# A change to a kernel

A Trainium2 kernel in raw Bass. Each change is traced through the code before it is run; then its result is given, and at the end why.

## The inputs

From the reference program:

~~~python
D_MODEL = 1024
BATCH = 1
SEQ = 256
DEPTH = 2
MIX_WIDTH = D_MODEL
GMLP_WIDTH = MIX_WIDTH // 2
N_GMLP_HEADS = 8
GMLP_HEAD_DIM = GMLP_WIDTH // N_GMLP_HEADS
CHUNK = 128
DIFF_WIDTH = MIX_WIDTH - GMLP_WIDTH
N_DIFF_HEADS = 4
DIFF_V_DIM = DIFF_WIDTH // N_DIFF_HEADS
DIFF_HEAD_DIM = DIFF_V_DIM // 2
BLOCK_Q = 128
IN_WIDTH = 2 * GMLP_WIDTH + 3 * DIFF_WIDTH
D_FF = ((8 * D_MODEL // 3 + 127) // 128) * 128
N_EXPERTS = 8
TOP_K = 2
D_FF_EXPERT = D_FF
N_DENSE = (DEPTH + 1) // 2
N_MOE = DEPTH // 2
N_MOD = 6
EPS = 1e-6
kernel_name = "hybrid_gmlp_diffattn_moe_adaln"
_drawn_inputs = setup_inputs
def setup_inputs(seed: int = 0) -> dict:
    key = jax.random.key(seed)
    ks = jax.random.split(key, 32)
    f32 = jnp.float32
    nrm = lambda k, shape, s: jax.random.normal(k, shape, f32) * s
    D = D_MODEL
    return {
        "x": nrm(ks[0], (BATCH, SEQ, D), 1.0),
        "c": nrm(ks[1], (BATCH, D), 1.0),
        "w_ada": nrm(ks[2], (DEPTH, D, N_MOD * D), 0.5 * D ** -0.5),
        "b_ada": nrm(ks[3], (DEPTH, N_MOD * D), 0.02),
        "norm1_g": 1.0 + nrm(ks[4], (DEPTH, D), 0.02),
        "norm2_g": 1.0 + nrm(ks[5], (DEPTH, D), 0.02),
        "w_in": nrm(ks[6], (DEPTH, D, IN_WIDTH), D ** -0.5),
        "w_out": nrm(ks[7], (DEPTH, MIX_WIDTH, D), MIX_WIDTH ** -0.5),
        "gmlp_vnorm_g": 1.0 + nrm(ks[8], (DEPTH, GMLP_WIDTH), 0.02),
        "gmlp_ws": nrm(ks[9], (DEPTH, N_GMLP_HEADS, CHUNK, CHUNK), CHUNK ** -0.5),
        "gmlp_bs": 1.0 + nrm(ks[10], (DEPTH, N_GMLP_HEADS, CHUNK), 0.1),
        "lam_q1": nrm(ks[11], (DEPTH, DIFF_HEAD_DIM), 0.1),
        "lam_k1": nrm(ks[12], (DEPTH, DIFF_HEAD_DIM), 0.1),
        "lam_q2": nrm(ks[13], (DEPTH, DIFF_HEAD_DIM), 0.1),
        "lam_k2": nrm(ks[14], (DEPTH, DIFF_HEAD_DIM), 0.1),
        "diff_subln_g": 1.0 + nrm(ks[15], (DEPTH, DIFF_V_DIM), 0.02),
        "ffn_w_gate": nrm(ks[16], (N_DENSE, D, D_FF), D ** -0.5),
        "ffn_w_up": nrm(ks[17], (N_DENSE, D, D_FF), D ** -0.5),
        "ffn_w_down": nrm(ks[18], (N_DENSE, D_FF, D), D_FF ** -0.5),
        "w_router": nrm(ks[19], (N_MOE, D, N_EXPERTS), D ** -0.5),
        "moe_w_gate": nrm(ks[20], (N_MOE, N_EXPERTS, D, D_FF_EXPERT), D ** -0.5),
        "moe_w_up": nrm(ks[21], (N_MOE, N_EXPERTS, D, D_FF_EXPERT), D ** -0.5),
        "moe_w_down": nrm(ks[22], (N_MOE, N_EXPERTS, D_FF_EXPERT, D), D_FF_EXPERT ** -0.5),
        "final_g": 1.0 + nrm(ks[23], (D,), 0.02),
    }
def setup_inputs(seed=0):
    import zlib
    import numpy as np
    out = dict(_drawn_inputs(seed))
    spreads = {}
    factors = {'norm1_g': 7.039,
     'norm2_g': 3.762,
     'gmlp_vnorm_g': 8.0,
     'lam_q1': 4.446,
     'lam_k1': 4.929,
     'lam_q2': 6.103,
     'lam_k2': 5.383,
     'diff_subln_g': 25.076,
     'final_g': 8.525}
    for name, (base, spread) in spreads.items():
        noise = np.random.default_rng([zlib.crc32(name.encode()), seed]).standard_normal(out[name].shape)
        drawn = base * np.exp(spread * noise) if base else spread * noise
        out[name] = __import__('jax').numpy.asarray(drawn.astype(out[name].dtype))
    for name, factor in factors.items():
        out[name] = (out[name] * factor).astype(out[name].dtype)
    return out
~~~

## The kernel

This version passes the check below. Parts that the changes do not touch are left out, as marked.

~~~python
import math
from contextlib import ExitStack
import numpy as np
import concourse.bass as bass
from concourse import mybir
from concourse.alu_op_type import AluOpType as ALU
ACT = mybir.ActivationFunctionType
AX = mybir.AxisListType
F32 = mybir.dt.float32
F32R = mybir.dt.float32r
I32 = mybir.dt.int32
U32 = mybir.dt.uint32
P = 128
D = 1024
KT = D // P
SEQ = 256
NT = SEQ // P
DEPTH = 2
GW = 512
NG = 8
GD = GW // NG
NH = 4
DV = 128
DH = 64
INW = 2 * GW + 3 * NH * DV
# ... lines 26 to 29 left out
CB = 512
EPS = 1e-6
NEG = -1e30
RING = 11
NB = 3
NB_MOE = 6
CHUNK = 2048
SUB = 1024
MOD_BLOCKS = 12
SPLITS_PER_BLOCK = 6
EXPERT_CHUNKS = 3 * NBLK
EXPERT_SPLITS = SPLITS_PER_BLOCK * NBLK
SILU_AFTER = [None, 1] + [0] * (NBLK - 2)
# ... lines 43 to 51 stand in the diff
def chunk_stream():
    s = [("ada", 0, j, half) for j in FIRST_ADA for half in range(2)]
    for layer in range(DEPTH):
        for j in range(INW // CB):
            for half in range(2):
# ... lines 57 to 67 stand in the diff
                    s += [("gate", 0, b, 0), ("up", 0, b, 0)]
                if BESIDE_FFN[b]:
                    s.append(("ada", *BESIDE_FFN[b], 0))
                if b >= 1:
                    s.append(("down", 0, b - 1, 0))
                if BESIDE_FFN[b]:
                    s.append(("ada", *BESIDE_FFN[b], 1))
    return s
def expert_chunks():
    s = []
# ... lines 78 to 83 left out
def trunk(nc, t, out):
    STREAM = chunk_stream()
    WHERE = {c: n for n, c in enumerate(STREAM)}
    ADA = [(c[1], c[2]) for c in STREAM if c[0] == "ada" and c[3] == 0]
# ... lines 88 to 91 left out
    S_OUT = [0, 0]
    S_IN[0] = 0
    S_OUT[0] = S_IN[0] + 4 * (INW // CB)
    S_FFN = S_OUT[0] + 4 * (D // CB)
    S_IN[1] = S_FFN + EXPERT_SPLITS
    S_OUT[1] = S_IN[1] + 4 * (INW // CB)
    S_MOE = S_OUT[1] + 4 * (D // CB)
# ... lines 99 to 104 left out
    with ctx:
# ... lines 106 to 115 left out
        raw = sb("raw", [P, RING, CHUNK])
        w_hi = sb("w_hi", [P, NB, SUB], F32R)
        w_lo = sb("w_lo", [P, NB, SUB], F32R)
        mod = sb("mod", [P, 6, D])
        at_mod = at[0] - 6 * D * 4
        x = sb("x", [P, NT, D])
        gain = sb("gain", [P, D])
# ... lines 123 to 125 left out
        before = sb("before", [P, P])
# ... lines 127 to 136 left out
        silu_c = sb("silu_c", [P, KT])
        c_rows = sb("c_rows", [KT, P])
        eps_col = sb("eps_col", [P, 1])
# ... lines 140 to 148 left out
        hT_hi = sb("hT_hi", [P, KT, SEQ], F32R)
        hT_lo = sb("hT_lo", [P, KT, SEQ], F32R)
# ... lines 151 to 156 left out
        gstat = sb("gstat", [P, 4 * NG * NT])
# ... lines 158 to 172 left out
        y_scaled = sb("y_scaled", [P, 2, CB], offset=zbase + NT * D * 4)
# ... lines 174 to 220 left out
        def hi_of(s):
            if s < S_MOE:
                return w_hi[:, s % NB, :]
            b = (s - S_MOE) % NB_MOE
            return more_hi[:, b, :] if b < NB else w_hi[:, (s - NB_MOE) % NB, :]
        def lo_of(s):
            if s < S_MOE:
                return w_lo[:, s % NB, :]
            b = (s - S_MOE) % NB_MOE
            if b < NB:
                return more_lo[:, b, :] if b < 2 else more_lo2[:, :]
            return w_lo[:, (s - NB_MOE) % NB, :]
        bank = [ctx.enter_context(nc.psum_tensor(f"bank{i}", [P, 512], F32)) for i in range(8)]
# ... lines 234 to 243 left out
        chunk_in = [sem(f"chunk_in{i}") for i in range(RING)]
        hi_done = sem("hi_done")
        split_done = sem("split_done")
        split_used = sem("split_used")
# ... lines 248 to 277 left out
        tr_lo = sem("tr_lo")
# ... lines 279 to 289 left out
        ua_done = sem("ua_done")
# ... lines 291 to 294 left out
        exp_done = sem("exp_done")
        a_done = sem("a_done")
        at_mm = sem("at_mm")
# ... lines 298 to 305 left out
        ob_done = sem("ob_done")
# ... lines 307 to 388 left out
        def taken(n, q):
            return 2 * n + q + 1
# ... lines 391 to 399 left out
        def _(sp):
# ... lines 401 to 405 left out
            for n, c in enumerate(STREAM):
                if n >= RING:
                    ahead = n + 1 if c[0] == "gate" else n
                    sp.wait_ge(split_done, freed(ahead - RING, STREAM[ahead - RING][0]))
# ... lines 410 to 418 left out
            def load_expert(e, turn):
                for j, (kind, b) in enumerate(EXPERT):
# ... lines 421 to 423 left out
                    sp.wait_ge(split_done, turn * EXPERT_SPLITS + freed(ahead - RING, past))
# ... lines 425 to 440 left out
        def _(pool):
# ... lines 442 to 445 left out
            pool.memset(eps_col[:, :], EPS).then_inc(pool_step, 1)
# ... lines 447 to 467 left out
            def bias(first, last):
                for i in range(first, last):
                    layer, j = ADA[i]
                    row = MOD_BLOCKS * layer + j
                    if i:
                        pool.wait_ge(bias_used, i)
                    pool.tensor_scalar(ada_bias[:, :], b_rows[:, :], ident[:, row:row + 1], 0.0, ALU.mult, ALU.add)\
                        .then_inc(bias_in, 1)
            def shift_h(i, dst, piece, quarters=(0, 2)):
                for n in quarters:
                    a, half = BY_HALF[n]
                    pool.wait_ge(h_scaled, 4 * i + n + 1)
                    cols = slice(CB * half, CB * half + CB)
                    pool.tensor_tensor(dst[:, a, cols], dst[:, a, cols], mod[:, piece, cols], ALU.add).then_inc(h_done, 1)
# ... lines 482 to 494 left out
            def v_scaled(layer):
                pool.wait_ge(vrstd_done, layer + 1)
                pool.wait_ge(vgain_in, 16 * (layer + 1))
                for a in range(NT):
                    va = z[:, a, GW:2 * GW]
                    vg = va.rearrange("p (g n) -> p g n", g=NG)
                    pool.tensor_tensor(vg, vg, gstat[:, NG * a:NG * a + NG].unsqueeze(2).to_broadcast([P, NG, GD]),
# ... lines 502 to 510 left out
            pool.wait_ge(consts, 1)
            pool.wait_ge(rows_in, 16)
            bias(0, 1)
            for i, name in enumerate(("lam_q1", "lam_k1", "lam_q2", "lam_k2")):
                broadcast(lam_rows[:, i, :, :], t[name].rearrange("l n -> (l n)"), lam_in)
            load_mixer(0)
            pool.dma_start(w_route[:, :, :], t["w_router"][0].rearrange("(k p) e -> p k e", p=P)).then_inc(route_in, 16)
            bias(1, 4)
            shift_h(0, h_tok, SH1, (0,))
            bias(4, 5)
            shift_h(0, h_tok, SH1, (2,))
            load_gain(1)
            load_vgain(0)
            bias(5, 6)
            v_squares(0)
            bias(6, 8)
            v_scaled(0)
            bias(8, 10)
            add_to_x(0, BY_HALF, y_scaled)
            shift_h(1, h_tok, SH2)
            load_gain(2)
            bias(10, 14)
            load_mixer(1)
            bias(14, 18)
            load_gain(3)
            bias(18, 20)
            add_to_x(1, BY_TILE, y_scaled)
            shift_h(2, h_tok, SH1)
            load_vgain(1)
            bias(20, 21)
            v_squares(1)
            bias(21, 23)
            v_scaled(1)
            bias(23, 24)
            add_to_x(2, BY_HALF, y_scaled)
# ... lines 546 to 551 left out
        def _(act):
# ... lines 553 to 557 left out
            def split_hi(s, src, like, base=0):
                buffers = NB if s < S_MOE else NB_MOE
                if s >= NB:
                    act.wait_ge(split_used, base + (s - buffers + 1))
                act.activation(like(hi_of(s)), src, ACT.Copy).then_inc(hi_done, 1)
            def flat(ap):
# ... lines 564 to 566 left out
            def wait_chunk(kind, n, base=0):
                slot, count = slot_count(kind, n)
                act.wait_ge(chunk_in[slot], base + count)
            def std_of_rows(i, junk):
                order = BY_HALF if i % 2 else BY_TILE
                for n, (a, half) in enumerate(order):
# ... lines 573 to 576 left out
                    cols = slice(CB * half, CB * half + CB)
                    then(act.activation(junk[:, a, cols], x[:, a, cols], ACT.Square, accum_out=ssq[:, half, a:a + 1]))
                    if half == 0:
                        then(act.activation(mean0[:, a:a + 1], ssq[:, 0, a:a + 1], ACT.Identity,
                                            bias=eps_col[:, 0:1], scale=1.0 / D))
                    else:
                        act.activation(std[:, a:a + 1], ssq[:, 1, a:a + 1], ACT.Sqrt, bias=mean0[:, a:a + 1],
                                       scale=1.0 / D).then_inc(std_done, 1)
            def transposed_hi(dst, i, half):
                for a in range(NT):
                    act.wait_ge(tr_mm, 4 * i + 2 * half + a + 1)
                    act.activation(dst[:, 4 * half:4 * half + 4, P * a:P * a + P],
                                   tr_bank(i, half, a)[:, :].rearrange("p (k n) -> p k n", k=4),
                                   ACT.Copy).then_inc(tr_hi, 1)
            ada_no = [4]
            def modulation_hi():
                i = ada_no[0]
                ada_no[0] += 1
                act.wait_ge(split_done, taken(WHERE[("ada", *ADA[i], 1)], 1))
                act.wait_ge(ada_mm, i)
                act.activation(ada_hi[:, :], ada_acc[:, :], ACT.Copy).then_inc(ada_hi_done, 1)
            def beside(i, piece):
                if piece in (1, 2):
                    transposed_hi(hT_hi, i, piece - 1)
            act.wait_ge(c_mm, 1)
            act.activation(silu_c[:, :], bank[6][:, 0:KT], ACT.Silu).then_inc(silu_c_done, 1)
# ... lines 603 to 606 left out
            for layer in range(DEPTH):
                std_of_rows(2 * layer, h_tok)
                def z_block(j):
                    act.wait_ge(split_used, S_IN[layer] + 4 * (j + 1))
# ... lines 611 to 615 left out
                for j in range(INW // CB):
                    for half in range(2):
                        n = WHERE[("in", layer, j, half)]
                        wait_chunk("in", n)
                        for q in range(2):
                            split_hi(S_IN[layer] + 4 * j + 2 * half + q,
                                     raw[:, n % RING, q * SUB:(q + 1) * SUB], flat)
                            beside(3 * layer, 4 * j + 2 * half + q)
                        if half == 0 and j:
                            if BESIDE_IN[layer][j - 1]:
                                modulation_hi()
                            z_block(j - 1)
                        if half == 0 and j == INW // CB - 1:
                            act.wait_ge(vstat_done, NT * (layer + 1))
                            act.activation(gstat[:, 16:32], gstat[:, 0:16], ACT.Sqrt, bias=eps_col[:, 0:1],
                                           scale=1.0 / GD).then_inc(vstd_done, 1)
                modulation_hi()
                act.wait_ge(split_used, S_IN[layer] + 4 * (INW // CB))
                for a in range(NT):
                    act.wait_ge(qk_mm, 4 * layer + a + 1)
                    act.activation(qT[:, :, P * a:P * a + P], qk_bank(0, a)[:, :].rearrange("p (h n) -> p h n", h=NH),
                                   ACT.Copy).then_inc(qk_out_a, 1)
                z_block(INW // CB - 1)
                if layer == 0:
                    act.wait_ge(lam_dots, 1)
                    act.activation(lam_exp[:, :, :], lam_sum[:, :, :], ACT.Exp).then_inc(lam_exps, 1)
                def exponentials(h):
                    st = hstat[:, h % 2, :]
                    act.wait_ge(negmax, NH * layer + h + 1)
                    for m in range(2):
                        for a in range(NT):
                            cols = slice(0, P) if a == 0 else slice(P, 3 * P)
# ... lines 648 to 659 stand in the diff
                                   ACT.Copy).then_inc(o_out, 1)
                    for a in range(NT):
# ... lines 662 to 681 stand in the diff
                        if b < NBLK:
                            n = WHERE[("gate", 0, b, 0)]
                            wait_chunk("gate", n)
                            wait_chunk("up", n + 1)
                            for q in range(4):
                                split_hi(S_FFN + split_in_block(b, q), gu_raw(n, q), pairs)
                                beside(2, 4 * b + q)
                                if q == 1 and b and BESIDE_FFN[b - 1]:
                                    modulation_hi()
                        if b:
# ... lines 692 to 694 left out
                            n = WHERE[("down", 0, b - 1, 0)]
                            wait_chunk("down", n)
                            for c in range(2):
                                split_hi(S_FFN + down_split(b - 1, c), down_raw(n, c), flat)
                        if b < NBLK:
                            for a in range(NT):
                                if a == 0:
                                    act.wait_ge(gu_mm, b + 1)
                                else:
                                    act.wait_ge(split_used, S_FFN + split_in_block(b, 3) + 1)
# ... lines 705 to 721 left out
            def expert_out_hi(turn):
                act.wait_ge(put_done, turn * 2 + 2)
                act.wait_ge(zero_mm, 1)
                act.wait_ge(split_used, turn * EXPERT_SPLITS + S_MOE)
# ... lines 726 to 732 left out
            act.activation(slot_gate[:, :], eps_col[:, :], ACT.Copy).then_inc(put_done, 1)
            then(act.activation(e2[:, 0, :], eps_col[:, :], ACT.Silu))
            act.wait_ge(rounds_done, 1)
            n_turns = act.value_load(rounds[0:1, 0:1], min_val=NE, max_val=2 * NE)
            with act.Fori(0, n_turns) as i:
                ring = i * (16 * EXPERT_CHUNKS // RING)
                splits = i * EXPERT_SPLITS
                blocks = i * NBLK
                def silu_of(b):
                    act.wait_ge(split_used, splits + (S_MOE + split_in_block(b, 3) + 1))
# ... lines 743 to 746 left out
                def down_hi(b):
                    n = N0 + EWHERE[("down", b)]
                    wait_chunk("down", n, ring)
                    for c in range(2):
                        split_hi(S_MOE + down_split(b, c), down_raw(n, c), flat, splits)
                for b in range(NBLK):
# ... lines 753 to 755 left out
                    for q in range(4):
                        split_hi(S_MOE + split_in_block(b, q), gu_raw(n, q), pairs, splits)
# ... lines 758 to 777 left out
        def _(dve):
# ... lines 779 to 783 left out
            def split_lo(s, count, src, like, splits=0):
                dve.wait_ge(hi_done, splits + (s + 1))
                dve.tensor_tensor(like(lo_of(s)), src, like(hi_of(s).bitcast(F32)),
                                  ALU.subtract).then_inc(split_done, 1)
            def flat(ap):
# ... lines 789 to 794 left out
            def ada_out_block():
# ... lines 796 to 798 left out
                piece, half = divmod(j, 2)
# ... lines 800 to 816 left out
            def ada_half(half, tiles=range(4)):
                i = ada_no[0]
                layer, j = ADA[i]
                acc = ada_acc2[:, :] if i < 4 and i % 2 else ada_acc[:, :]
                start = 2 if i < 4 else 0
                if half == 0 and tiles[0] == start:
                    if 2 <= i <= 4:
                        dve.wait_ge(ada_mm, i - 1)
                    if i > 4:
                        dve.wait_ge(ada_split, i - 4)
                    dve.wait_ge(bias_in, i + 1)
                n = WHERE[("ada", layer, j, half)]
                dve.wait_ge(chunk_in[n % RING], landed(n))
                for q in tiles:
                    k = 4 * half + q
                    first = half == 0 and q == start
                    ins = dve.scalar_tensor_tensor(
                        out=acc, in0=raw[:, n % RING, CB * q:CB * q + CB], scalar=silu_c[:, k:k + 1],
                        in1=ada_bias[:, :] if first else acc, op0=ALU.mult, op1=ALU.add)
                    if first:
                        ins.then_inc(bias_used, 1)
                        dve.wait_ge(bias_used, i + 1)
                    elif q < 3:
                        then(ins)
                    else:
                        ins.then_inc(split_done, 2)
                        dve.wait_ge(split_done, taken(n, 1))
                if half == 1 and tiles[-1] == 3:
                    ada_no[0] += 1
            def modulation_lo():
                i = ada_lo_no[0]
                ada_lo_no[0] += 1
                dve.wait_ge(ada_hi_done, i - 3)
                dve.tensor_tensor(ada_lo[:, :], ada_acc[:, :], ada_hi[:, :].bitcast(F32), ALU.subtract)\
                   .then_inc(ada_split, 1)
            def ada_block():
                ada_half(0)
                ada_half(1)
            def ada_flush():
                while ada_evac[0] < ada_lo_no[0]:
                    ada_out_block()
            def norm(i, a_piece, b_piece, dst, quarters=range(4)):
                order = BY_HALF if a_piece is not None else BY_TILE
                for n in quarters:
# ... lines 861 to 864 left out
                    cols = slice(CB * half, CB * half + CB)
# ... lines 866 to 869 left out
                    if b_piece is not None and n % 2:
                        dve.wait_ge(h_scaled, 4 * i + n + 1)
                        dve.tensor_tensor(dst[:, a, cols], dst[:, a, cols], mod[:, b_piece, cols], ALU.add).then_inc(h_own, 1)
            def transposed_lo(hi, lo, i, half):
                for a in range(NT):
                    dve.wait_ge(tr_hi, 4 * i + 2 * half + a + 1)
                    dve.tensor_tensor(lo[:, 4 * half:4 * half + 4, P * a:P * a + P],
                                      tr_bank(i, half, a)[:, :].rearrange("p (k n) -> p k n", k=4),
                                      hi[:, 4 * half:4 * half + 4, P * a:P * a + P].bitcast(F32),
                                      ALU.subtract).then_inc(tr_lo, 1)
            def beside(i, piece):
                if piece in (0, 1):
                    transposed_lo(hT_hi, hT_lo, i, piece)
# ... lines 883 to 905 left out
            for layer in range(DEPTH):
                dve.wait_ge(ada_out, ada_evac[0])
                norm(2 * layer, SC1, SH1, h_tok, range(4) if layer else range(2, 4))
                for j in range(INW // CB):
                    for half in range(2):
                        n = WHERE[("in", layer, j, half)]
                        for q in range(2):
# ... lines 913 to 915 left out
                            if q == 0 and half == 0 and j and BESIDE_IN[layer][j - 1]:
                                modulation_lo()
                            if BESIDE_IN[layer][j]:
                                ada_half(half, (2 * q, 2 * q + 1))
                        if half == 1:
                            ada_flush()
# ... lines 922 to 939 left out
                        if (j, half) == (3, 1):
                            for a in range(NT):
                                dve.wait_ge(v_step, NT * layer + a + 1)
                                dve.tensor_reduce(gstat[:, NG * a:NG * a + NG],
                                                  z[:, a, 4 * CB:5 * CB].rearrange("p (g n) -> p g n", g=NG),
                                                  axis=AX.X, op=ALU.add).then_inc(vstat_done, 1)
                        if (j, half) == (INW // CB - 1, 0):
                            dve.wait_ge(vstd_done, layer + 1)
                            dve.reciprocal(gstat[:, 0:16], gstat[:, 16:32]).then_inc(vrstd_done, 1)
                modulation_lo()
                ada_flush()
                dve.wait_ge(split_used, S_IN[layer] + 4 * (INW // CB))
                for a in range(NT):
                    dve.wait_ge(qk_mm, 4 * layer + NT + a + 1)
                    dve.tensor_copy(kT[:, :, P * a:P * a + P],
                                    qk_bank(1, a)[:, :].rearrange("p (h n) -> p h n", h=NH)).then_inc(qk_out_v, 1)
                def head_max(h):
                    st = hstat[:, h % 2, :]
                    dve.wait_ge(sc_mm, NH * layer + h + 1)
                    for m in range(2):
                        for a in range(NT):
                            cols = slice(0, P) if a == 0 else slice(P, 3 * P)
                            ins = dve.reduce_max(st[:, 2 * m + a:2 * m + a + 1], score_bank(h, m)[:, cols], AX.X)
                            if m + a == 2:
                                then(ins)
                    dve.tensor_scalar(st[:, 4:8], st[:, 0:4], -DH ** -0.5, None, ALU.mult).then_inc(negmax, 1)
                def head_maps(h):
                    st = hstat[:, h % 2, :]
                    p1, p2 = prob[:, h % 2, 0, :], prob[:, h % 2, 1, :]
                    dve.wait_ge(exp_done, 4 * (NH * layer + h + 1))
                    then(dve.reciprocal(st[:, 12:16], st[:, 8:12]))
                    then(dve.tensor_tensor(st[:, 14:16], st[:, 14:16], lam[:, layer:layer + 1].to_broadcast([P, 2]), ALU.mult))
                    parts = [slice(0, P), slice(P, 3 * P)]
                    for a in range(NT):
                        ins = dve.tensor_scalar(p2[:, parts[a]], p2[:, parts[a]], st[:, 14 + a:15 + a], None, ALU.mult)
                        if a:
                            then(ins)
                    for a in range(NT):
                        ins = dve.scalar_tensor_tensor(out=p1[:, parts[a]], in0=p1[:, parts[a]],
                                                       scalar=st[:, 12 + a:13 + a], in1=p2[:, parts[a]],
                                                       op0=ALU.mult, op1=ALU.subtract)
                    ins.then_inc(a_done, 1)
                if layer == 0:
                    dve.wait_ge(lam_exps, 1)
                    then(dve.tensor_tensor(lam[:, :], lam_exp[:, 0, :], lam_exp[:, 1, :], ALU.subtract))
                    for i in range(DEPTH):
                        then(dve.tensor_scalar(lam[:, i:i + 1], lam[:, i:i + 1], 0.8 - 0.6 * math.exp(-0.3 * i), None, ALU.add))
                head_max(0)
                head_max(1)
                for half in range(2):
                    dve.wait_ge(vm_mm, 2 * layer + half + 1)
                    for g in range(4):
                        gg = 4 * half + g
# ... lines 993 to 1003 stand in the diff
                    for h in range(NH):
# ... lines 1005 to 1027 stand in the diff
                        if b < NBLK:
                            n = WHERE[("gate", 0, b, 0)]
                            for q in range(4):
                                split_lo(S_FFN + split_in_block(b, q), taken(n, q), gu_raw(n, q), pairs)
                                beside(2, 4 * b + q)
                                if q == 1 and b and BESIDE_FFN[b - 1]:
                                    modulation_lo()
                                if q >= 2 and BESIDE_FFN[b]:
                                    ada_half(0, (2 * q - 4, 2 * q - 3))
                        if b:
# ... lines 1038 to 1040 left out
                            n = WHERE[("down", 0, b - 1, 0)]
                            for c in range(2):
                                split_lo(S_FFN + down_split(b - 1, c), taken(n, c), down_raw(n, c), flat)
                                if c == 0 and BESIDE_FFN[b]:
                                    ada_half(1, (0, 1))
# ... lines 1046 to 1050 left out
                        if BESIDE_FFN[b]:
                            ada_half(1, (2, 3) if b else range(4))
                        ada_flush()
                    dve.wait_ge(ada_out, ada_evac[0])
                    scale_updates(1, BY_TILE, lambda a, half: bank[2 * a + half][:, :], G2,
                                  lambda a, half: dve.wait_ge(split_used, S_FFN + EXPERT_SPLITS), y_scaled)
# ... lines 1057 to 1161 left out
        def _(pe):
            def three(dst, a_hi, a_lo, b_hi, b_lo, first, last):
                pe.matmul(dst, a_hi, b_hi, start=first, stop=False)
                pe.matmul(dst, a_lo, b_hi, start=False, stop=False)
                return pe.matmul(dst, a_hi, b_lo, start=False, stop=last)
            ada_no = [4]
            def ada_first(i, half):
# ... lines 1169 to 1172 left out
                pe.wait_ge(chunk_in[n % RING], landed(n))
# ... lines 1174 to 1177 left out
                if half == 1:
                    pe.wait_ge(split_done, taken(n, 1))
                    acc = ada_acc2 if i % 2 else ada_acc
                    pe.matmul(dst, ones_r[:, :].bitcast(F32), acc[:, :], start=False, stop=True).then_inc(ada_mm, 1)
            def ada_sum():
                i = ada_no[0]
                ada_no[0] += 1
                layer, j = ADA[i]
                pe.wait_ge(ada_split, i - 3)
                pe.wait_ge(ada_out, i)
                pe.matmul(bank[7][:, :], ones_r[:, :], ada_hi[:, :], start=True, stop=False)
                pe.matmul(bank[7][:, :], ones_r[:, :], ada_lo[:, :], start=False, stop=True).then_inc(ada_mm, 1)
            def keep_warm(n, b=7):
                for _ in range(n):
                    pe.matmul(bank[b][:, :].rearrange("p (g n) -> p g n", g=4), ones_r[:, :],
                              ones_r[:, :].unsqueeze(1).to_broadcast([P, 4, P]), start=True, stop=True)
            def transposes(i, half, src, ready):
                for a in range(NT):
                    ready(a)
                    for k in range(4):
                        last = pe.transpose(tr_bank(i, half, a)[:, P * k:P * k + P], src(a, 4 * half + k), ident[:, :])
                    last.then_inc(tr_mm, 1)
# ... lines 1200 to 1202 left out
            def qk_transposes(layer):
                pe.wait_ge(z_out, NT * ((INW // CB) * layer + 4))
                for part in range(2):
                    for a in range(NT):
                        for h in range(NH):
                            c0 = 2 * GW + NH * DV * part + DV * h
                            last = pe.transpose(qk_bank(part, a)[:, P * h:P * h + P], z[:, a, c0:c0 + DV], ident[:, :])
                        last.then_inc(qk_mm, 1)
            def project(kind, layer, s0, blocks, evacuated, i, more):
                for j in range(blocks):
                    for sub in range(4):
                        if j == 0 and sub in (0, 2):
                            pe.wait_ge(tr_lo, 4 * i + 2 + sub)
# ... lines 1216 to 1219 left out
                        if kind == "in" and sub == 3 and j and BESIDE_IN[layer][j - 1]:
                            ada_sum()
# ... lines 1222 to 1228 left out
                        pe.wait_ge(split_done, taken(WHERE[(kind, layer, j, sub // 2)], sub % 2))
                        if sub == 0:
                            evacuated(j)
                        for a in range(NT):
                            for kk in range(2):
                                k = 2 * sub + kk
                                cols = slice(CB * kk, CB * kk + CB)
                                last = three(bank[2 * (j % 2) + a][:, :], hT_hi[:, k, P * a:P * a + P],
                                             hT_lo[:, k, P * a:P * a + P], hi_of(s)[:, cols], lo_of(s)[:, cols],
                                             k == 0, k == KT - 1)
                        last.then_inc(split_used, 1)
            pe.wait_ge(consts, 8)
            pe.wait_ge(first_in, 16)
            pe.transpose(bank[6][:, 0:KT], c_rows[:, :], ident[0:KT, 0:KT]).then_inc(c_mm, 1)
# ... lines 1243 to 1248 left out
            for layer in range(DEPTH):
                if layer:
                    keep_warm(WARM_NORM, 6)
# ... lines 1252 to 1255 left out
                project("in", layer, S_IN[layer], INW // CB, z_free, 3 * layer, lambda: h_transposes(3 * layer, 2 * layer, 1))
                ada_sum()
                def scores(h):
                    for a in range(NT):
                        for m in range(2):
                            dst = score_bank(h, m)
                            cols = slice(0, P) if a == 0 else slice(P, 3 * P)
                            rows = slice(DH * m, DH * m + DH)
                            pe.matmul(dst[:, cols], qT[rows, h, P * a:P * a + P], kT[rows, h, 0:P * (a + 1)],
                                      start=(a == 0), stop=False, skip_group_check=True)
                    for a in range(NT):
                        for m in range(2):
                            cols = slice(P * 2 * a, P * 2 * a + P)
                            last = pe.matmul(score_bank(h, m)[:, cols], ident_r[:, :], future[:, :],
                                             start=False, stop=True, skip_group_check=True)
                    last.then_inc(sc_mm, 1)
                pe.wait_ge(qk_out_a, NT * (layer + 1))
                pe.wait_ge(qk_out_v, NT * (layer + 1))
                scores(0)
                pe.wait_ge(z_out, NT * (INW // CB) * (layer + 1))
                scores(1)
                pe.wait_ge(ws_out, 2 * (layer + 1))
                pe.wait_ge(v_done, NT * (layer + 1))
                for half in range(2):
                    for g in range(4):
                        gg = 4 * half + g
# ... lines 1282 to 1297 stand in the diff
                    v0 = 2 * GW + 2 * NH * DV + DV * h
                    dst = FB * (h % 2)
                    pe.matmul(bank[6][:, dst:dst + DV], aT[:, 0:P], z[:, 0, v0:v0 + DV], start=True, stop=True)
# ... lines 1301 to 1319 stand in the diff
                    for b in range(NBLK + 1):
                        for q in range(4):
                            if q == 3 and b and BESIDE_FFN[b - 1]:
                                ada_sum()
                            if b < NBLK:
                                if b == 0 and q in (0, 2):
                                    pe.wait_ge(tr_lo, 4 * 2 + 2 + q)
                                if b == 0 and q == 1:
                                    h_transposes(2, 1, 1)
                                s = S_FFN + split_in_block(b, q)
                                pe.wait_ge(split_done, taken(WHERE[("gate", 0, b, 0)], q))
                                if q == 0 and b:
                                    pe.wait_ge(act_done, NT * b)
                                for a in range(NT):
                                    for kk in range(2):
                                        k = 2 * q + kk
                                        wh = hi_of(s).rearrange("p (g k n) -> p g k n", g=2, k=2)[:, :, kk, :]
                                        wl = lo_of(s).rearrange("p (g k n) -> p g k n", g=2, k=2)[:, :, kk, :]
                                        last = three(bank[4 + a][:, :].rearrange("p (g n) -> p g n", g=2),
                                                     hT_hi[:, k, P * a:P * a + P], hT_lo[:, k, P * a:P * a + P], wh, wl,
                                                     k == 0, k == KT - 1)
                                    if q == 3 and a == 0:
                                        last.then_inc(gu_mm, 1)
                                last.then_inc(split_used, 1)
# ... lines 1344 to 1350 left out
                        if b:
                            pe.wait_ge(fT_lo_done, b)
                            for c in range(2):
                                s = S_FFN + down_split(b - 1, c)
                                pe.wait_ge(split_done, taken(WHERE[("down", 0, b - 1, 0)], c))
                                for a in range(NT):
                                    for half in range(2):
                                        cols = slice(CB * half, CB * half + CB)
                                        last = three(bank[2 * a + half][:, :], fT_hi[:, a, P * c:P * c + P],
                                                     fT_lo[:, a, P * c:P * c + P], hi_of(s)[:, cols], lo_of(s)[:, cols],
                                                     b == 1 and c == 0, b == NBLK and c == 1)
                                last.then_inc(split_used, 1)
# ... lines 1363 to 1371 left out
            for a in range(NT):
                for k in range(KT):
                    last = pe.matmul(bank[4][:, NE * a:NE * a + NE], r_hT[:, k, P * a:P * a + P], w_route[:, k, :],
                                     start=(k == 0), stop=(k == KT - 1))
# ... lines 1376 to 1392 left out
            def scatter(turn):
# ... lines 1394 to 1396 left out
                for half in range(2):
                    cols = slice(CB * half, CB * half + CB)
# ... lines 1399 to 1412 left out
            with pe.Fori(0, n_turns) as i:
# ... lines 1414 to 1417 left out
                for b in range(NBLK + 1):
                    if b == 1:
                        pe.wait_ge(m_add, i * 4 + 5)
                    for q in range(4):
                        if b < NBLK:
                            s = S_MOE + split_in_block(b, q)
                            pe.wait_ge(split_done, splits + taken(N0 + EWHERE[("gate", b)], q))
# ... lines 1425 to 1430 left out
                            last.then_inc(split_used, 1)
# ... lines 1432 to 1449 left out
                    if b:
                        pe.wait_ge(m_tl, blocks + b)
                        for c in range(2):
                            s = S_MOE + down_split(b - 1, c)
                            pe.wait_ge(split_done, splits + taken(N0 + EWHERE[("down", b - 1)], c))
                            for half in range(2):
                                cols = slice(CB * half, CB * half + CB)
# ... lines 1457 to 1459 left out
                            last.then_inc(split_used, 1)
# ... lines 1461 to 1477 left out
~~~

## The check

Each version is built for the chip and then run in the instruction-level simulator with its race detector on. The run must end, and the outputs must be finite and agree with the reference within bounds. A version can fail by a data race, a semaphore race, a deadlock, NaN or inf, wrong values, a read of memory that it has not written, or a refusal by the build. The simulator fills memory that was never written with NaN and refuses most reads of bytes that still belong to an earlier tile.

## Change 1, to the kernel above

~~~diff
--- before.py
+++ after.py
@@ -43,9 +43,8 @@
 BY_HALF = [(0, 0), (1, 0), (0, 1), (1, 1)]
 BY_TILE = [(0, 0), (0, 1), (1, 0), (1, 1)]
 SH1, SC1, G1, SH2, SC2, G2 = range(6)
-BESIDE_IN = [[None, (0, 4), (0, 5), (0, 6), (0, 7)], [None, (1, 7), (1, 8), (1, 9), (1, 10)]]
-BESIDE_MIX = [(0, 8), (1, 11)]
-BESIDE_OUT = [(0, 9), None]
+BESIDE_IN = [[(0, 4), (0, 5), (0, 6), (0, 7), (0, 8)], [None, (1, 7), (1, 8), (1, 9), (1, 10)]]
+BESIDE_OUT = [(0, 9), (1, 11)]
 BESIDE_FFN = [(0, 10), (0, 11), (1, 0), (1, 1), (1, 2), (1, 3), (1, 4), (1, 5), (1, 6), None, None, None]
 FIRST_ADA = [2, 0, 3, 1]
 WARM_HEAD, WARM_MIX, WARM_NORM = 8, 16, 24
@@ -57,11 +56,9 @@
                 s.append(("in", layer, j, half))
                 if BESIDE_IN[layer][j]:
                     s.append(("ada", *BESIDE_IN[layer][j], half))
-        s += [("ada", *BESIDE_MIX[layer], half) for half in range(2)]
-        for j in range(D // CB):
-            s += [("out", layer, j, half) for half in range(2)]
-            if j == 0 and BESIDE_OUT[layer]:
-                s += [("ada", *BESIDE_OUT[layer], half) for half in range(2)]
+        s += [("out", layer, 0, 0), ("out", layer, 1, 0)]
+        for half in range(2):
+            s += [("ada", *BESIDE_OUT[layer], half), ("out", layer, half, 1)]
         if layer == 0:
             for b in range(NBLK + 1):
                 if b < NBLK:
@@ -648,12 +645,10 @@
                             act.activation(prob[:, h % 2, m, cols], score_bank(h, m)[:, cols], ACT.Exp,
                                            bias=st[:, 4 + 2 * m + a:5 + 2 * m + a], scale=DH ** -0.5,
                                            accum_out=st[:, 8 + 2 * m + a:9 + 2 * m + a]).then_inc(exp_done, 1)
-                exponentials(0)
-                for h in range(NH):
-                    if h + 1 < NH:
-                        exponentials(h + 1)
+                def head_out(h):
                     act.wait_ge(at_mm, NH * layer + h + 1)
                     act.activation(aT[:, :], bank[4 + h % 2][:, 0:3 * P], ACT.Copy).then_inc(at_out, 1)
+                def head_sums(h):
                     act.wait_ge(o_mm, NH * layer + h + 1)
                     act.activation(z[:, :, 2 * GW + DV * h:2 * GW + DV * h + DV],
                                    bank[6][:, FB * (h % 2):FB * (h % 2) + FB].rearrange("p (a n) -> p a n", a=NT),
@@ -662,20 +657,36 @@
                         c0 = FB * (h % 2) + DV * a
                         act.activation(vsq[:, DV * a:DV * a + DV], bank[6][:, c0:c0 + DV], ACT.Square,
                                        accum_out=gstat[:, 32 + NH * a + h:33 + NH * a + h]).then_inc(osq_done, 1)
+                def out_hi(piece):
+                    j, half = (piece // 2) % 2, piece // 4
+                    n = WHERE[("out", layer, j, half)]
+                    wait_chunk("out", n)
+                    q = piece % 2
+                    split_hi(S_OUT[layer] + piece, raw[:, n % RING, q * SUB:(q + 1) * SUB], flat)
+                exponentials(0)
+                exponentials(1)
+                head_out(0)
+                exponentials(2)
+                head_sums(0)
+                head_out(1)
+                exponentials(3)
+                head_sums(1)
+                head_out(2)
+                head_sums(2)
+                act.activation(gstat[:, 56:57], eps_col[:, :], ACT.Sqrt)
+                transposed_hi(hT_hi, 3 * layer + 1, 0)
+                out_hi(0)
+                head_out(3)
+                head_sums(3)
                 act.wait_ge(osq_done, NT * NH * (layer + 1))
                 act.activation(gstat[:, 40:48], gstat[:, 32:40], ACT.Sqrt, bias=eps_col[:, 0:1],
                                scale=1.0 / DV).then_inc(ostd_done, 1)
-                modulation_hi()
-                for j in range(D // CB):
-                    for half in range(2):
-                        n = WHERE[("out", layer, j, half)]
-                        wait_chunk("out", n)
-                        for q in range(2):
-                            split_hi(S_OUT[layer] + 4 * j + 2 * half + q,
-                                     raw[:, n % RING, q * SUB:(q + 1) * SUB], flat)
-                            beside(3 * layer + 1, 4 * j + 2 * half + q)
-                if BESIDE_OUT[layer]:
-                    modulation_hi()
+                for piece in range(1, 8):
+                    out_hi(piece)
+                    if piece == 3:
+                        transposed_hi(hT_hi, 3 * layer + 1, 1)
+                    if piece == 6:
+                        modulation_hi()
                 std_of_rows(2 * layer + 1, h_tok if layer == 0 else m_htok)
                 if layer == 0:
                     for b in range(NBLK + 1):
@@ -993,11 +1004,21 @@
                         ug = z[:, :, GD * gg:GD * gg + GD]
                         dve.scalar_tensor_tensor(out=ug, in0=bank[4 + half][:, 2 * GD * g:2 * GD * g + 2 * GD].rearrange("p (a n) -> p a n", a=NT),
                                                  scalar=bsT[:, gg:gg + 1], in1=ug, op0=ALU.add, op1=ALU.mult).then_inc(ua_done, 1)
-                for h in range(NH):
-                    head_maps(h)
-                    if h + 2 < NH:
-                        head_max(h + 2)
-                ada_block()
+                def out_lo(piece):
+                    j, half = (piece // 2) % 2, piece // 4
+                    n = WHERE[("out", layer, j, half)]
+                    q = piece % 2
+                    split_lo(S_OUT[layer] + piece, taken(n, q), raw[:, n % RING, q * SUB:(q + 1) * SUB], flat)
+                head_maps(0)
+                head_max(2)
+                head_maps(1)
+                head_max(3)
+                head_maps(2)
+                head_maps(3)
+                dve.wait_ge(at_mm, NH * (layer + 1))
+                transposed_lo(hT_hi, hT_lo, 3 * layer + 1, 0)
+                out_lo(0)
+                out_lo(1)
                 dve.wait_ge(ostd_done, layer + 1)
                 then(dve.reciprocal(gstat[:, 48:56], gstat[:, 40:48]))
                 for a in range(NT):
@@ -1005,23 +1026,22 @@
                         oh = z[:, a, 2 * GW + DV * h:2 * GW + DV * h + DV]
                         dve.scalar_tensor_tensor(out=oh, in0=oh, scalar=gstat[:, 48 + NH * a + h:49 + NH * a + h],
                                                  in1=subln[:, :], op0=ALU.mult, op1=ALU.mult).then_inc(ob_done, 1)
+                out_lo(2)
+                out_lo(3)
+                ada_half(0, (0, 1))
+                transposed_lo(hT_hi, hT_lo, 3 * layer + 1, 1)
+                ada_half(0, (2, 3))
+                out_lo(4)
+                ada_half(1, (0, 1))
+                out_lo(5)
+                ada_half(1, (2, 3))
+                out_lo(6)
                 modulation_lo()
-                for j in range(D // CB):
-                    for half in range(2):
-                        n = WHERE[("out", layer, j, half)]
-                        for q in range(2):
-                            split_lo(S_OUT[layer] + 4 * j + 2 * half + q, taken(n, q),
-                                     raw[:, n % RING, q * SUB:(q + 1) * SUB], flat)
-                            beside(3 * layer + 1, 4 * j + 2 * half + q)
-                    if j == 0 and BESIDE_OUT[layer]:
-                        ada_block()
-                ada_flush()
-                if BESIDE_OUT[layer]:
-                    modulation_lo()
+                out_lo(7)
                 ada_flush()
                 dve.wait_ge(ada_out, ada_evac[0])
                 scale_updates(2 * layer, BY_HALF, lambda a, half: bank[2 * half + a][:, :], G1,
-                              lambda a, half: dve.wait_ge(split_used, S_OUT[layer] + 4 * (half + 1)), y_scaled)
+                              lambda a, half: dve.wait_ge(split_used, S_OUT[layer] + 6 + 2 * half), y_scaled)
                 if layer == 0:
                     norm(1, SC2, SH2, h_tok)
                     for b in range(NBLK + 1):
@@ -1282,16 +1302,12 @@
                         last = pe.matmul(bank[4 + half][:, 2 * GD * g:2 * GD * g + 2 * GD].rearrange("p (a n) -> p a n", a=NT),
                                          wsT[:, gg, :], z[:, :, GW + GD * gg:GW + GD * gg + GD], start=True, stop=True)
                     last.then_inc(vm_mm, 1)
-                for h in range(NH):
-                    keep_warm(WARM_HEAD)
+                def head_map(h):
                     pe.wait_ge(a_done, NH * layer + h + 1)
-                    if h < 2:
-                        pe.wait_ge(ua_done, 8 * layer + 4 * (h + 1))
                     for i in range(3):
                         last = pe.transpose(bank[4 + h % 2][:, P * i:P * i + P], prob[:, h % 2, 0, P * i:P * i + P], ident[:, :])
                     last.then_inc(at_mm, 1)
-                    if h + 2 < NH:
-                        scores(h + 2)
+                def head_values(h):
                     pe.wait_ge(at_out, NH * layer + h + 1)
                     if h:
                         pe.wait_ge(osq_done, NT * (NH * layer + h))
@@ -1301,19 +1317,48 @@
                     pe.matmul(bank[6][:, dst + DV:dst + 2 * DV], aT[:, P:2 * P], z[:, 0, v0:v0 + DV], start=True, stop=False)
                     pe.matmul(bank[6][:, dst + DV:dst + 2 * DV], aT[:, 2 * P:3 * P], z[:, 1, v0:v0 + DV],
                               start=False, stop=True).then_inc(o_mm, 1)
+                pe.wait_ge(exp_done, 4 * (NH * layer + 1))
+                scores(2)
+                pe.wait_ge(ua_done, 8 * (layer + 1))
+                head_map(0)
+                pe.wait_ge(exp_done, 4 * (NH * layer + 2))
+                scores(3)
+                head_values(0)
+                keep_warm(WARM_HEAD)
+                head_map(1)
+                head_values(1)
+                keep_warm(WARM_HEAD)
+                head_map(2)
+                head_values(2)
                 def mix_tile(a, k):
                     c0 = P * k if k < 4 else 2 * GW + P * (k - 4)
                     return z[:, a, c0:c0 + P]
                 tr = 3 * layer + 1
-                keep_warm(WARM_MIX)
-                def o_transposes():
-                    transposes(tr, 1, mix_tile, lambda a: pe.wait_ge(ob_done, NH * (NT * layer + a + 1)))
-                    ada_sum()
-                transposes(tr, 0, mix_tile, lambda a: pe.wait_ge(ua_done, 8 * (layer + 1)))
-                project("out", layer, S_OUT[layer], D // CB, lambda j: None, tr,
-                        o_transposes)
-                if BESIDE_OUT[layer]:
-                    ada_sum()
+                def out_piece(piece):
+                    j, half, q = (piece // 2) % 2, piece // 4, piece % 2
+                    s = S_OUT[layer] + piece
+                    pe.wait_ge(split_done, taken(WHERE[("out", layer, j, half)], q))
+                    for a in range(NT):
+                        for kk in range(2):
+                            k = 4 * half + 2 * q + kk
+                            cols = slice(CB * kk, CB * kk + CB)
+                            last = three(bank[2 * j + a][:, :], hT_hi[:, k, P * a:P * a + P], hT_lo[:, k, P * a:P * a + P],
+                                         hi_of(s)[:, cols], lo_of(s)[:, cols], k == 0, k == KT - 1)
+                    last.then_inc(split_used, 1)
+                transposes(tr, 0, mix_tile, lambda a: None)
+                head_map(3)
+                head_values(3)
+                pe.wait_ge(tr_lo, 4 * tr + 2)
+                out_piece(0)
+                out_piece(1)
+                out_piece(2)
+                transposes(tr, 1, mix_tile, lambda a: pe.wait_ge(ob_done, NH * (NT * layer + a + 1)))
+                out_piece(3)
+                pe.wait_ge(tr_lo, 4 * tr + 4)
+                for piece in range(4, 8):
+                    out_piece(piece)
+                    if piece == 6:
+                        ada_sum()
                 if layer == 0:
                     keep_warm(WARM_NORM, 6)
                     h_transposes(2, 1, 0)
~~~

### Trace

1. The hunks in order.
- Constants: layer 0's `BESIDE_IN` becomes `[(0, 4), (0, 5), (0, 6), (0, 7), (0, 8)]`, `BESIDE_MIX` goes, and `BESIDE_OUT` is `[(0, 9), (1, 11)]`. This touches `STREAM`, `WHERE` and the `raw` slots.
- `chunk_stream`: "out" chunks go in order (0,0), (1,0), then an ada half and an "out" half, twice.
- ACT: the head loop splits into `head_out` and `head_sums`, and the out loop's body becomes `out_hi`; a dummy Sqrt goes into `gstat[:, 56:57]`; one `modulation_hi` sits at piece 6.
- DVE, first part: `out_lo`; the heads are unrolled; `transposed_lo` is moved up behind a wait on `at_mm`.
- DVE, second part: the ada halves are interleaved with `out_lo(2..7)`; the `scale_updates` wait becomes `S_OUT + 6 + 2 * half`.
- PE, first part: `head_map` and `head_values` are split; the waits on `exp_done` and `ua_done` move.
- PE, second part: `out_piece` replaces `project("out", ...)`; transposes and `ada_sum` are reordered.

2. Numbering after the constants hunk. `ADA` takes ada chunks of half 0 in stream order. `FIRST_ADA = [2, 0, 3, 1]` gives i = 0 to 3. With `INW // CB` = (1024 + 3·512)/512 = 5, layer 0's in loop adds (0,4) to (0,8) as i = 4 to 8, at j = 0 to 4. `BESIDE_OUT[0]` = (0,9) is i = 9. The ffn list has nine entries, i = 10 to 18. Layer 1 adds (1,7) to (1,10) as 19 to 22 and (1,11) as 23. That is 24 blocks, 2·`MOD_BLOCKS`, so none is lost. Each layer 0 block from i = 4 to i = 8 is now needed one in-block earlier than before.

3. Does `ada_acc` clash at i = 4, now at j = 0? DVE takes `2 <= i <= 4` and does `dve.wait_ge(ada_mm, i - 1)`, which is 3. Block 2, the last to use `ada_acc`, is the third to increment `ada_mm`. The overwrite is ordered.

4. Who supplies the bias rows? Each block starts with `dve.wait_ge(bias_in, i + 1)`, and `bias_in` is raised once per row by the Pool's `bias(first, last)`. The printed Pool program is not in the diff: `bias(0, 1)`, `bias(1, 4)`, `shift_h(0, ..., (0,))`, `bias(4, 5)`, `shift_h(0, ..., (2,))`, loads, `bias(5, 6)`, `v_squares(0)`, `bias(6, 8)`, `v_scaled(0)`, `bias(8, 10)`. The cumulative values are 1, 4, 5, 6, 8, 10. The demand has shifted, so each trip has to be matched with this order.

5. First trip, j = 0, i = 4: needs `bias_in` 5. The Pool passes `shift_h` quarter 0, which waits `h_scaled` for 1, and then `bias(4, 5)`, whose `bias_used` wait of 4 is met by blocks 0 to 3. DVE's `norm` precedes the j loop, so the wait is met.

6. j = 1, i = 5: needs 6. `bias(5, 6)` waits `bias_used` 5, raised by the first instruction of i = 4 in the preceding trip. The `shift_h` quarter 2 before it depends on `norm`, already passed. Met.

7. j = 2, i = 6: needs 7, from `bias(6, 8)` behind `v_squares(0)`. The body of `v_squares` is left out. By the columns `GW:2*GW` it needs block 1 of z, put out by ACT's `z_block(1)` in j = 2, half 0. Before that, ACT does `split_hi` for s = 8 and 9, which wait `split_used` 6 and 7, and `modulation_hi` for i = 5, which waits `ada_mm` 5. The PE gives these in j = 1 from split work DVE has already done, with `ada_sum` of i = 4 at sub 3. `z_block(1)` waits `split_used` 8, also j = 1 work. No later DVE instruction appears in the chain, so on the printed lines this closes. Row 6 then waits `bias_used` 6, from i = 5.

8. j = 3, i = 7: needs 8. The second row of `bias(6, 8)` waits `bias_used` 7, raised by i = 6. Met. The Pool's `bias_in` stands at 8 and its next call is `v_scaled(0)`.

9. j = 4, i = 8, half 0, q = 0: can DVE get `bias_in` 9? `if BESIDE_IN[layer][j]: ada_half(half, (2 * q, 2 * q + 1))` is now true for j = 4 with (0, 8), and `ada_no[0]` is 8 after four blocks of the loop. `half == 0 and tiles[0] == start` holds with start 0, so DVE stops at `bias_in >= 9`.
- Row 8 comes from `bias(8, 10)`, which the Pool issues only after `v_scaled(0)`.
- `v_scaled` begins `pool.wait_ge(vrstd_done, layer + 1)`, that is 1.
- The printed increment of `vrstd_done` is DVE's `dve.reciprocal(gstat[:, 0:16], gstat[:, 16:32]).then_inc(vrstd_done, 1)`, under `if (j, half) == (INW // CB - 1, 0)`, that is (4, 0). That test stands after `for q in range(2)`, at the level of the `half` body, hence behind the blocked `ada_half` in DVE's stream.
So DVE waits for Pool and Pool waits for DVE.

10. Can anything break the cycle? The Pool's call list from `bias(0, 1)` to `add_to_x(2, ...)` is printed without a gap, so no other `bias` call comes between. The increment of `bias_in` sits on the Pool `tensor_scalar` only. The waits sit in each engine's own stream; the overview page of the Trainium skill gives every engine its own instruction stream and program counter, synchronized only through semaphores, so no later DVE reciprocal can be reached past the wait. With the former list, j = 4 held i = 7, which needs 8, available before `v_scaled(0)`. That agrees with the passing constants, and layer 1 still fits: i = 21 and 22 at j = 3 and 4 come from `bias(21, 23)` before `v_scaled(1)`. Only layer 0 is shifted by one. The cycle holds on every schedule.

11. Remaining places, briefly. `out_piece` accumulates k = 0 to 7 in `bank[2 * j + a]`: pieces 0, 1, 4, 5 for j = 0 and 2, 3, 6, 7 for j = 1, with `start` at k = 0 in a separate bank each. The `scale_updates` waits are 6 for half 0, covering pieces 0 to 5, and 8 for half 1; both match. The rewritten `hT_hi` half 0 is written after `transposes(tr, 0)`; `out_hi(0)` precedes `head_out(3)`, while PE's `head_map(3)` follows the transposes and needs only `a_done`. DVE waits `at_mm` for four heads before reading the transposes' low parts, which PE meets without DVE's later work. `gstat[:, 56:57]` lies within `4 * NG * NT` = 64 columns. The definitions of `score_bank` and `tr_bank` are left out, so bank sharing there is undecided; those instructions follow the in loop, which DVE never finishes.

12. Weighing: the cycle in steps 9 and 10 is certain and is met in layer 0's in projection, before any of the rewritten head or out code runs. Steps 3 to 8 show no earlier race on the printed lines. The forecast is a deadlock between DVE's `bias_in` 9 and Pool's `vrstd_done` 1.

Verdict before the run: it deadlocks (chance of passing: 3 in 100).

### Result

The version deadlocked.

~~~text
DeadlockException: Deadlock detected!
simulate(): machine quiescent with 40 timeline(s) still parked — deadlock:
  core 0 I-1108: parked on SemWait { wait: SyncWait { sync_type: semaphore, id: 112, ant_name: Some("split_done"), wait_mode: sem_ge_imm, wait_value: Some(56), wait_reg: None }, receive_overhead_ns: 4 }
  core 0 I-215: parked on SemWait { wait: SyncWait { sync_type: semaphore, id: 112, ant_name: Some("split_done"), wait_mode: sem_ge_imm, wait_value: Some(50), wait_reg: None }, receive_overhead_ns: 0 }
  core 0 I-2417: parked on SemWait { wait: SyncWait { sync_type: semaphore, id: 121, ant_name: Some("bias_in"), wait_mode: sem_ge_imm, wait_value: Some(9), wait_reg: None }, receive_overhead_ns: 11 }
  core 0 I-4278: parked on SemWait { wait: SyncWait { sync_type: semaphore, id: 112, ant_name: Some("split_done"), wait_mode: sem_ge_imm, wait_value: Some(50), wait_reg: None }, receive_overhead_ns: 29 }
~~~

## Trying a fix

Step 9 found it: `bias_in` 9 is DVE's wait for block 8; `split_done` 50 and 56 equal `taken(24, 1)` and `taken(27, 1)`, behind it. The excerpt omits Pool's `vrstd_done` wait. Row 8 must precede `v_scaled(0)`; layer 1's rows already do.

~~~diff
--- before.py
+++ after.py
@@ -521,7 +521,7 @@
             bias(5, 6)
             v_squares(0)
-            bias(6, 8)
+            bias(6, 9)
             v_scaled(0)
-            bias(8, 10)
+            bias(9, 10)
             add_to_x(0, BY_HALF, y_scaled)
             shift_h(1, h_tok, SH2)
~~~

Row 8 now waits only for `bias_used` 8, which block 7 raises at j = 3, so DVE passes its wait and reaches the reciprocal that `v_scaled(0)` needs. Row 9 follows `bias_used` 9 and still precedes its use beside the out projection; the total stays 24. The remaining risk is the rewritten head and out code, never reached, where `tr_bank` and `score_bank` are left out. Its printed counts agree. Chance of passing: 83 in 100.

The patched version passed the check.

The pass confirms that moving row 8 ahead of `v_scaled(0)` breaks the cycle; the patched version was not run on a chip. It cures the fault and keeps the whole change. Nothing is given up: `bias_used` 8 is raised at j = 3, before the reciprocal that `v_scaled(0)` awaits anyway. The pass shows no fault in the rewritten head and out code, but does not settle its left-out bank definitions.

## Why change 1 failed

A producer that hands out rows in program order must issue each row before any wait of its own that can be met only after that row has been taken. Before the change, j = 4 held the block of row 7, which the Pool issued ahead of `v_scaled(0)`; row 8 served `BESIDE_MIX`, after DVE's reciprocal.

A chip would hang too (not run): the Trainium skill's page "Debugging Trainium Hangs" names unsatisfiable semaphore waits as a cause, and the code's cycle depends on no timing.

The trace in hindsight. The forecast was right. Step 9 decided it, with step 10 excluding any other source of the ninth row. Step 1 is wrong in one detail that does not bear on the verdict: it says that PE's waits on `exp_done` move, but the diff removes no such wait from PE and adds two, before `scores(2)` and `scores(3)`. Step 7 rested on the left-out body of `v_squares`; the message supports it, since DVE passed i = 6 and i = 7 before it stopped. Step 11 left `score_bank` and `tr_bank` open. The failing run stops before that code and settles nothing there; the patched version, which passed, shows only that the simulator finds no fault in it. No second fault showed.

To carry over. When a change moves blocks earlier on a consuming engine, recount the producer's printed call order against each block's new place, and check that no wait of the producer ahead of that block's row needs work which the consumer issues only after that block.
